# A change to a kernel

A Trainium2 kernel in raw Bass. Each change is traced through the code before it is run; then its result is given, and at the end why.

## The inputs

From the reference program:

~~~python
D_MODEL = 2048
BATCH = 1
SEQ = 128
DEPTH = 2
DEC_BATCH = 1
DEC_SEQ = 512
PAST_LEN = 128
GRID_W = 64
QBLOCK = 128
CHUNK = 128
ROPE_THETA = 10000.0
EPS = 1e-6
A_GROUPS = 8
A_GROUP_CH = 128
A_WIDTH = A_GROUPS * A_GROUP_CH
B_HEADS = 8
B_KV_HEADS = 2
B_HEAD_DIM = 128
B_GROUP = B_HEADS // B_KV_HEADS
B_WIDTH = B_HEADS * B_HEAD_DIM
B_KV_WIDTH = B_KV_HEADS * B_HEAD_DIM
IN0_WIDTH = 3 * A_WIDTH + 2 * B_WIDTH + 2 * B_KV_WIDTH
OUT0_WIDTH = A_WIDTH + B_WIDTH
C_HEADS = 16
C_QK_DIM = 64
C_V_DIM = 2 * C_QK_DIM
C_QK_WIDTH = C_HEADS * 2 * C_QK_DIM
C_V_WIDTH = C_HEADS * C_V_DIM
IN1_WIDTH = 2 * C_QK_WIDTH + 2 * C_V_WIDTH
LAMBDA_INIT_1 = 0.8 - 0.6 * math.exp(-0.3 * 1)
kernel_name = "hybrid_gmlp_gqa_diffattn_dit_step"
F32 = jnp.float32
_drawn_inputs = setup_inputs
def setup_inputs(seed: int = 0) -> dict:
    key = jax.random.key(seed)
    ks = jax.random.split(key, 32)
    D = D_MODEL
    def nrm(k, shape, s):
        return jax.random.normal(k, shape, F32) * s
    return {
        "x_prompt": nrm(ks[0], (BATCH, SEQ, D), 1.0),
        "x_sample": nrm(ks[1], (DEC_BATCH, DEC_SEQ, D), 1.0),
        "cache_k0": nrm(ks[2], (DEC_BATCH, PAST_LEN, B_KV_HEADS, B_HEAD_DIM), 1.0),
        "cache_v0": nrm(ks[3], (DEC_BATCH, PAST_LEN, B_KV_HEADS, B_HEAD_DIM), 1.0),
        "cache_k1": nrm(ks[4], (DEC_BATCH, PAST_LEN, C_HEADS, 2, C_QK_DIM), 1.0),
        "cache_v1": nrm(ks[5], (DEC_BATCH, PAST_LEN, C_HEADS, C_V_DIM), 1.0),
        "c": nrm(ks[6], (DEC_BATCH, D), 1.0),
        "c_ctx": nrm(ks[7], (D,), 1.0),
        "w_ada0": nrm(ks[8], (D, 3 * D), D ** -0.5),
        "b_ada0": nrm(ks[9], (3 * D,), 0.02),
        "norm_g0": 1.0 + nrm(ks[10], (D,), 0.02),
        "w_in0": nrm(ks[11], (D, IN0_WIDTH), D ** -0.5),
        "w_s0": nrm(ks[12], (A_GROUPS, CHUNK, CHUNK), CHUNK ** -0.5),
        "b_s0": nrm(ks[13], (A_GROUPS, CHUNK), 0.02),
        "q_norm_g0": 1.0 + nrm(ks[14], (B_HEAD_DIM,), 0.02),
        "k_norm_g0": 1.0 + nrm(ks[15], (B_HEAD_DIM,), 0.02),
        "w_out0": nrm(ks[16], (OUT0_WIDTH, D), OUT0_WIDTH ** -0.5),
        "w_ada1": nrm(ks[17], (D, 3 * D), D ** -0.5),
        "b_ada1": nrm(ks[18], (3 * D,), 0.02),
        "norm_g1": 1.0 + nrm(ks[19], (D,), 0.02),
        "w_in1": nrm(ks[20], (D, IN1_WIDTH), D ** -0.5),
        "lambda_q1": nrm(ks[21], (C_QK_DIM,), 0.1),
        "lambda_k1": nrm(ks[22], (C_QK_DIM,), 0.1),
        "lambda_q2": nrm(ks[23], (C_QK_DIM,), 0.1),
        "lambda_k2": nrm(ks[24], (C_QK_DIM,), 0.1),
        "subln_g1": 1.0 + nrm(ks[25], (C_V_DIM,), 0.02),
        "w_out1": nrm(ks[26], (C_V_WIDTH, D), C_V_WIDTH ** -0.5),
        "final_g": 1.0 + nrm(ks[27], (D,), 0.02),
    }
def setup_inputs(seed=0):
    import zlib
    import numpy as np
    out = dict(_drawn_inputs(seed))
    spreads = {}
    factors = {'cache_k0': 6.216,
     'cache_v0': 5.251,
     'norm_g0': 3.244,
     'b_s0': 6.481,
     'q_norm_g0': 8.0,
     'k_norm_g0': 2.832,
     'norm_g1': 3.269,
     'lambda_q1': 8.0,
     'lambda_k1': 8.0,
     'lambda_q2': 2.668,
     'subln_g1': 30.908,
     'final_g': 7.99,
     'cache_k1': 8.0,
     'cache_v1': 8.0}
    for name, (base, spread) in spreads.items():
        noise = np.random.default_rng([zlib.crc32(name.encode()), seed]).standard_normal(out[name].shape)
        drawn = base * np.exp(spread * noise) if base else spread * noise
        out[name] = jnp.asarray(drawn.astype(out[name].dtype))
    for name, factor in factors.items():
        out[name] = (out[name] * factor).astype(out[name].dtype)
    return out
~~~

## The kernel

This version passes the check below. Parts that the changes do not touch are left out, as marked.

~~~python
import math
from contextlib import ExitStack
import concourse.bass as bass
from concourse import mybir
F32 = mybir.dt.float32
F32R = mybir.dt.float32r
I32 = mybir.dt.int32
ACT = mybir.ActivationFunctionType
ALU = mybir.AluOpType
AX_X = mybir.AxisListType.X
P = 128
D = 2048
KT = D // P
NC = 512
TS, TT = 4, 5
NTOK = TT * P
EPS = 1e-6
UNITS = KT // 2
RAW = 4
ADA = 4
RING = 4
# ... lines 22 to 24 left out
W_CREDIT = RING
ACC_CREDIT = 1
N_SETUP = 3 + 4 + 1
LAMBDA_INIT = 0.8 - 0.6 * math.exp(-0.3)
N_ADA0 = 64
N_PAIRS = N_ADA0 // 2
COLUMNS_AFTER = {4 * m + 5: m for m in range(7)}
PROJECT_AFTER = {8 * b + 11 + x: 4 * b + x for b in range(3) for x in range(4)}
C_L0 = 0
C_P0 = C_L0 + 3
C_O0 = C_P0 + 8
C_L1 = C_O0 + 4
C_O1 = C_L1 + 16
# ... lines 38 to 47 stand in the diff
AFTER_GATE = 2
GATE_TILES = [1, 1, 1, 1, 1, 1, 1, 2, 1, 2, 1, 2, 1, 0, 0, 0]
SLOTS = KT * TT
# ... lines 51 to 70 left out
def chain(parts):
    for part in parts:
        yield from part
def kernel_program(nc, a, outs):
    L0, L1 = Layer(0, 8, 1, ORDER0), Layer(1, 16, 2, ORDER1)
    y_prompt, y_sample, new_k0, new_v0, new_k1, new_v1 = outs
    ctx = ExitStack()
    with ctx:
        def sb(name, shape, dt=F32):
# ... lines 80 to 87 stand in the diff
        w_hi = sb("w_hi", [P, RING, NC], F32R)
        w_lo = sb("w_lo", [P, RING, NC], F32R)
        stage = sb("stage", [P, TT, NC])
        tables = sb("tables", [P, 2 * TS * P])
        rope_c = tables[:, 0:TS * P]
        rope_s = tables[:, TS * P:2 * TS * P]
        consts = sb("consts", [P, 258])
# ... lines 95 to 97 left out
        vcol = sb("vcol", [P, P])
        ada_sum = sb("ada_sum", [P, 2, NC])
        rows = [ada_sum[:, n, :] for n in range(2)]
        cond = sb("cond", [P, 4 * KT])
        cond4 = cond[:, :].rearrange("p (k c) -> p k c", c=4)
        modcol = [sb(f"modcol{l}", [P, 32, 2]) for l in range(2)]
        gq = sb("gq", [P, P])
        gk = sb("gk", [P, P])
        gsub = sb("gsub", [P, P])
        bsT = sb("bsT", [P, 8])
        small = sb("small", [P, 96])
        work = sb("work", [P, 3 * D])
        taken = [0]
        def part(*shape):
            n = math.prod(shape)
            at = work[:, taken[0]:taken[0] + n]
            taken[0] += n
            return at if len(shape) == 1 else at.rearrange("p (a b) -> p a b", b=shape[1])
# ... lines 116 to 119 left out
        cv_in = part(P)
        rope_b = part(TS * P)
        weights = part(4, 640)
# ... lines 123 to 133 stand in the diff
                  raw[:, TT * NC:2 * TT * NC].rearrange("p (t n) -> p t n", t=TT),
                  blk[1], stage]
        x_old = blk[0]
        gate_b = work[:, 2 * TT * NC:(2 * TT + 2) * NC].rearrange("p (k n) -> p k n", k=2)
        gate_bias = rope_a[:, :]
        ws_t = sb("ws_t", [P, 1024])
        third = sb("third", [P, 640])
# ... lines 141 to 147 stand in the diff
        junk = wT[0][:, 0:2, :].rearrange("p k q -> p (k q)")
        ssq = sb("ssq", [P, 20])
        rstd = sb("rstd", [P, TT])
        sums = ssq[:, 0:10]
        inv_sums = ssq[:, 10:20]
        squares = [at.rearrange("p (t d) -> p t d", t=TT) for at in (weights[:, 0, :], ws_t[:, 0:640])]
        ps = ctx.enter_context(nc.psum_tensor("ps", [P, 8, NC], F32))
        TURN = 5
# ... lines 156 to 160 left out
        turned = ps[:, TURN:TURN + 2, :].rearrange("p a b -> p (a b)")[:, 0:NTOK]
        ADA0_ROW = 5
        x_square = [ps[:, 2 * n:2 * n + 2, :].rearrange("p a b -> p (a b)")[:, 0:NTOK] for n in range(2)]
        root_wide = x_square[0]
        def dram(name, shape):
            return nc.dram_tensor(name, shape, F32, kind="Internal").ap()
        z_d = [dram("z0", (11, P, TT, NC)), dram("z1", (16, P, TT, NC))]
        o_d = [dram("o0", (TT, P, D)), dram("o1", (TT, P, D))]
        kn_d = dram("kn", (L0.heads, P, P))
        x_d = dram("x1", (TT, P, D))
# ... lines 171 to 177 stand in the diff
        pool_passed = sem("pool_passed")
        w_hi_ready = sem("w_hi_ready")
        w_lo_ready = sem("w_lo_ready")
# ... lines 181 to 193 left out
        ada0_taken = sem("ada0_taken")
# ... lines 195 to 197 left out
        x0_in = [sem(f"x0_in{b}") for b in range(4)]
# ... lines 199 to 203 left out
        roots_wide = sem("roots_wide")
        sq_done = sem("sq_done")
# ... lines 206 to 212 left out
        turn_mid = sem("turn_mid")
# ... lines 214 to 234 left out
        class AttnSems:
            def __init__(self, l):
# ... lines 237 to 245 left out
                self.v_hi = s("v_hi")
# ... lines 247 to 254 left out
                self.o_done = s("o_done")
                self.o_stored = s("o_stored")
# ... lines 257 to 280 stand in the diff
                w_units[name] = a[name].rearrange("(u k p) n -> u p k n", k=2, p=P)
            return w_units[name][i]
        @block.sync
        def _(sp):
            def load_ada(part, tiles):
                m, name, col = part
                w = a[name].rearrange("(t p) n -> t p n", p=P)
                for kt in tiles:
                    if kt >= ADA or not isinstance(m, int) or m > 0:
# ... lines 290 to 322 stand in the diff
                     (bsT[:, :], a["spatial_bias"])]
            for n, name in enumerate(("lambda_q1", "lambda_k1", "lambda_q2", "lambda_k2")):
# ... lines 325 to 345 stand in the diff
                    sp.dma_start(*setup[x]).then_inc(setup_in, 16)
            def shift_scale(m):
# ... lines 348 to 359 stand in the diff
                load_chunk(i + C_P0, "w_in0", i * NC, ada=shift_scale(i + 2), tail=shift_scale(i + 1))
            load_chunk(C_P0 + 6, "w_in0", 6 * NC + 1536, ada=gate(0, 0), tail=shift_scale(7))
            load_chunk(C_P0 + 7, "w_in0", 7 * NC + 1536, tail=gate(0, 0))
            load_chunk(C_O0, "w_out0", 0)
            load_chunk(C_O0 + 1, "w_out0", NC, ada=gate(0, 1))
            with sp.Fori(2, 4) as j:
                load_chunk(j + C_O0, "w_out0", j * NC, ada=gate(0, j), tail=gate(0, j - 1))
            load_chunk(C_L1, "w_in1", 0, tail=gate(0, 3))
            load_chunk(C_L1 + 1, "w_in1", D, ada=gate(1, 0))
            load_chunk(C_L1 + 2, "w_in1", 2 * D, tail=gate(1, 0))
            with sp.Fori(1, 4) as g:
                for n in range(3):
                    load_chunk(g * 3 + (C_L1 + n), "w_in1", g * NC + n * D)
            with sp.Fori(0, 4) as i:
                load_chunk(i + (C_L1 + 12), "w_in1", i * NC + 3 * D)
            load_chunk(C_O1, "w_out1", 0)
            load_chunk(C_O1 + 1, "w_out1", NC, ada=gate(1, 1))
            with sp.Fori(2, 4) as j:
                load_chunk(j + C_O1, "w_out1", j * NC, ada=gate(1, j), tail=gate(1, j - 1))
            load_ada(gate(1, 3), range(12, 16))
            halves = raw[:, 0:2 * TT * NC].rearrange("p (j t n) -> p j t n", j=2, t=TT)
            for t in range(TT):
                y = y_sample[0][t * P:(t + 1) * P, :] if t < TS else y_prompt[0]
                sp.wait_ge(fin_ready, t + 1)
                sp.dma_start(y[:, 3 * NC:4 * NC], last_x[3][:, t, :]).then_inc(fin_stored, 16)
                sp.wait_ge(fin_scaled, t + 1)
                sp.dma_start(y[:, 2 * NC:3 * NC], last_x[2][:, t, :]).then_inc(fin_stored, 16)
                sp.dma_start(y[:, 0:2 * NC].rearrange("p (j n) -> p j n", j=2), halves[:, :, t, :]).then_inc(
                    fin_stored, 16)
        class Pace:
            def __init__(self, at, per):
                self.at, self.per = at, per
            def due(self, slot):
                return sum(1 for x in self.at if x == slot % self.per)
# ... lines 394 to 399 left out
        pace1g = Pace([x * 6 // 5 for x in AT1], SLOTS)
        def slot(F, b):
# ... lines 402 to 411 stand in the diff
                eng.wait_ge(w_used, c * 15 + (k + 1 + W_CREDIT))
            elif k == -1:
                eng.wait_ge(acc_ready, c * 5 + ACC_CREDIT)
            else:
                eng.wait_ge(w_used, (c - 1) * 15 + (KT + k + 1 + W_CREDIT))
        def attention_pe(pe, L, h, order=None, tiles=()):
# ... lines 418 to 424 left out
            def turn(q, blocks):
# ... lines 426 to 430 left out
                if q == (3 if tiles else 2) and L.n == 0:
                    pe.wait_ge(mod_free, 9 if isinstance(h, int) and h == 7 else h + 3)
                for n, src in enumerate(blocks):
                    last = nc.tensor.transpose(ps[:, bank, n * P:(n + 1) * P], src, ident)
# ... lines 435 to 460 left out
            for kind in order or L.order:
# ... lines 462 to 505 left out
                elif kind == "G":
# ... lines 507 to 509 left out
                    for g in range(4):
                        at = (half * 4 + g) * P
# ... lines 512 to 517 left out
        def _(pe):
            def feed_turn(F, kt):
                if kt % 4 == 0:
                    pe.wait_ge(src_ready, 4 * F + kt // 4 + 1)
                if kt > 0 and F % 2 == 0:
                    pe.wait_ge(turn_mid, 8 * F + kt)
# ... lines 524 to 529 left out
            def project_tile(c, n, kt, step=None, F=None):
                if F is not None:
                    pe.wait_ge(turn_free, 16 * F + kt + 1)
                pe.wait_ge(w_lo_ready, c * KT + (kt + 1))
# ... lines 534 to 545 left out
            def project_tiles(c, n, step):
                for t in range(TT):
                    for kt in range(BY_TILES, KT):
                        if t == 0:
                            pe.wait_ge(w_lo_ready, c * KT + (kt + 1))
# ... lines 551 to 576 left out
            def square_sums():
                pe.wait_ge(squares_summed, 1)
                for t in range(TT):
                    last = nc.tensor.matmul(ps[:, MOD_ROWS[0], 16 + t:17 + t], third[:, t * P:(t + 1) * P], ones[:, 0:1],
                                            start=True, stop=True)
                last.then_inc(sums_ready, 1)
            def spread_roots():
                pe.wait_ge(roots_ready, 1)
                for c0, c1 in ((0, TS * P), (TS * P, NTOK)):
                    last = nc.tensor.matmul(root_wide[:, c0:c1], ones, third[:, c0:c1], start=True, stop=True)
                last.then_inc(roots_wide, 1)
            def ada0_pair(i):
                m = i // 4
                if i % 4 == 0 and m >= 2:
                    pe.wait_ge(row_taken, m - 1)
                for u in (2 * i, 2 * i + 1):
                    wait_ada0_landed(pe, u)
# ... lines 594 to 600 stand in the diff
                pe.wait_ge(row_taken, m + 1)
                if m >= 2:
                    pe.wait_ge(ada0_read, m // 2)
                for x in range(4):
                    at = m % 2 * 8 + 2 * x
                    last = nc.tensor.matmul(ps[:, MOD_ROWS[0], at:at + 2], rows[m % 2][:, x * P:(x + 1) * P],
# ... lines 607 to 620 left out
            def finish_at(at, n, gate, step=None):
                def both(slot):
                    if slot == at:
# ... lines 624 to 632 left out
            def finish(steps):
                for _ in steps:
                    pass
            pe.sem_inc(w_used, W_CREDIT)
# ... lines 637 to 646 stand in the diff
                if i + 1 in PROJECT_AFTER:
                    project_tile(C_L0, 0, PROJECT_AFTER[i + 1], F=0)
            ada0_finish(7)
            for kt in range(12, KT):
                project_tile(C_L0, 0, kt, F=0)
            project_chunk(C_L0 + 1, 1)
            project_chunk(C_L0 + 2, 2, finish_at(2, 0, False))
            def pair0(i, pace, order=None, tiles=(), ada=True):
# ... lines 655 to 661 left out
                if not ada:
                    project_chunk(i + C_P0, i + 3, step)
                elif tiles:
# ... lines 665 to 670 left out
            pe.wait_ge(tables_in, 16 * 3)
# ... lines 672 to 703 left out
        def attention_act(act, L, h, order=None, last_head=False):
            s = S[L.n]
            NT, NS = L.n_turn, L.n_scores
            def turn(r, pieces):
                act.wait_ge(s.t_ready, h * NT + (r + 1))
                for (c0, c1), dst, *rows in pieces:
                    r0, r1, to, scale = rows or (0, P, 0, 1.0)
                    dst, src = dst[to:to + r1 - r0, :], ps[r0:r1, turn_bank(r), c0:c1]
# ... lines 712 to 716 left out
            def scores(n, u, src, width):
# ... lines 718 to 721 left out
                if L.maps == 2:
                    dst = (first_map, second_map)[m][u]
                else:
                    dst = weights[:, u, :] if u < TS else wts_p
                dst = dst[:, 0:width]
# ... lines 727 to 738 left out
            def value_hi():
                act.wait_ge(s.v_in, h * 32 + 32)
                nc.scalar.copy(vv[0][:, 0:TT, :], v_in[:, :, :])
                nc.scalar.copy(vv[0][:, TT, :], cv_in[:, :]).then_inc(s.v_hi, 1)
# ... lines 743 to 756 left out
            for kind in order or L.order:
# ... lines 758 to 766 left out
                elif kind == "S":
# ... lines 768 to 776 left out
                elif kind == "P":
                    width = 256 if p < 2 else P
                    act.wait_ge(s.pv_ready, h * 3 + (p + 1))
                    nc.scalar.copy(oT[:, 0:width], ps[:, TURN, 0:width]).then_inc(s.pv_copied, 1)
                    p += 1
                yield
        @block.scalar
        def _(act):
# ... lines 785 to 796 stand in the diff
                    if k < KT:
                        split_hi(c, k)
                    elif not last:
# ... lines 800 to 802 left out
            def evacuate(c, n, step=None):
                act.wait_ge(stage_free, n + 1)
                for t in range(TT):
                    act.wait_ge(acc_ready, c * 5 + (t + 1 + ACC_CREDIT))
                    nc.scalar.copy(stage[:, t, :], ps[:, t, :]).then_inc(acc_free, 1)
# ... lines 808 to 810 left out
            def evacuate_gate(c, n):
                act.wait_ge(stage_free, n + 1)
                for t in range(TT):
                    act.wait_ge(acc_ready, c * 5 + (t + 1 + ACC_CREDIT))
                    nc.scalar.activation(stage[:, t, :], ps[:, t, :], ACT.Tanh, scale=0.5).then_inc(tanh_done, 1)
            def feed_hi(F, kt):
                if F % 2 == 0:
                    act.wait_ge(turn_mid, 8 * F + kt + 1)
                    src = h5
                else:
                    act.wait_ge(turn_ready, 16 * F + (kt - 15))
                    src = turned
                nc.scalar.copy(hT_hi[:, kt, :], src).then_inc(turn_hi, 1)
            def feed_beside(F):
                return lambda kt: feed_hi(F, kt + FEED) if kt + FEED < KT else None
            def square_tile(n, m):
                act.drain()
                act.wait_ge(out_done, n * TT + m + 1)
                nc.scalar.activation(junk, stage[:, m, :], ACT.Square,
                                     accum_out=ssq[:, bass.ds((n % 4) * TT + m, 1)]).then_inc(sq_done, 1)
# ... lines 831 to 835 left out
            def finish(steps):
                for _ in steps:
                    pass
            act.wait_ge(columns_in, 16)
            nc.scalar.activation(small[:, 64:96], vcol[:, 0:32], ACT.Tanh, scale=0.5).then_inc(setup_act, 1)
            act.sem_inc(S[0].s_exp, 1)
# ... lines 842 to 856 stand in the diff
                for kt in range(4 * b, 4 * b + 4):
                    split_hi(C_L0, kt)
                for kt in range(4 * b, 4 * b + 4):
                    feed_hi(0, kt)
            for kt in range(AHEAD):
                split_hi(C_L0 + 1, kt)
            evacuate(C_L0, 0)
            with act.Fori(0, 2) as i:
                split_chunk(i + (C_L0 + 1))
                evacuate(i + (C_L0 + 1), i + 1)
# ... lines 867 to 1018 left out
        def attention_dve(dve, L, h, order=None, tiles=(), last_head=False, before=None):
            s = S[L.n]
            NT, NS = L.n_turn, L.n_scores
            def turn(r, pieces):
                dve.wait_ge(s.t_hi, h * NT + (r + 1))
                for (c0, c1), hi, lo, *rows in pieces:
                    r0, r1, to, scale = rows or (0, P, 0, 1.0)
                    lo, src, hi = lo[to:to + r1 - r0, :], ps[r0:r1, turn_bank(r), c0:c1], hi[r0:r1, :].bitcast(F32)
# ... lines 1027 to 1038 left out
            def combine(u):
                width = 640 if u < TS else P
                dst = first_map[u][:, 0:width]
# ... lines 1042 to 1050 left out
            def value_lo():
                dve.wait_ge(s.v_hi, h + 1)
# ... lines 1053 to 1057 left out
            def back(n, t0, count):
# ... lines 1059 to 1066 left out
                for k in range(count):
                    at = (t0 + k) * L.maps
# ... lines 1069 to 1091 left out
            for kind in order or L.order:
# ... lines 1093 to 1112 left out
                elif kind == "L":
                    for _ in spatial_norms[normed]:
                        pass
                    normed += 1
                elif kind == "G":
# ... lines 1118 to 1129 left out
                if before is not None and not 3 <= n <= 4 and not (kind == "T" and r == 4):
                    next(before, None)
                if b == 3 and L.n == 0:
                    for _ in next_norm:
                        pass
                    dve.drain().then_inc(s.o_done, 1)
                yield
        @block.vector
# ... lines 1138 to 1144 stand in the diff
                    k = kt + AHEAD
                    if k < KT:
                        split_lo(c, k)
                    elif not last:
# ... lines 1149 to 1151 left out
            def evacuate_gate(c, n, m):
                for t in range(TT):
                    dve.wait_ge(tanh_done, m * TT + (t + 1))
                    nc.vector.scalar_tensor_tensor(stage[:, t, :], stage[:, t, :], 1.0, ps[:, t, :], ALU.add,
                                                   ALU.mult).then_inc(acc_free, 1)
                dve.drain().then_inc(stage_full, 1)
            def ada_tile(m, kt):
                dve.drain()
                dve.wait_ge(ada_landed[kt % ADA], m * 16 * (KT // ADA) + 16 * (kt // ADA + 1))
                for k in range(2):
                    w, c = ada_raw[:, kt % ADA, :], cond[:, 4 * kt + 2 * k:4 * kt + 2 * k + 1]
# ... lines 1163 to 1176 left out
            def ada0_row(m):
                dve.wait_ge(ada0_taken, UNITS * (m + 1))
# ... lines 1179 to 1181 left out
            def ada0_columns(b):
                dve.wait_ge(ada0_done, 2 * b + 2)
                for m in range(2):
                    at = 4 * b + 16 * m
# ... lines 1186 to 1217 left out
            def feed_block(F, b):
# ... lines 1219 to 1224 left out
                else:
                    dve.wait_ge(o_in[b % 2], F // 2 * 32 + (b // 2 + 1) * 16)
                    dve.wait_ge(g_in, F // 2 * 64 + (b + 1) * 16)
                    nc.vector.scalar_tensor_tensor(x, stage[:, :, :] if b > 0 else blk[1], 0.5, x, ALU.mult, ALU.mult)
                dve.drain().then_inc(src_ready, 1)
            def feed_lo(F, kt):
                src = h5 if F % 2 == 0 else turned
                dve.wait_ge(turn_hi, 16 * F + kt + 1)
                nc.vector.tensor_tensor(hT_lo[:, kt, :], src, hT_hi[:, kt, :].bitcast(F32),
                                        ALU.subtract).then_inc(turn_free, 1)
            def feed_mid(F, k):
                dve.drain()
# ... lines 1237 to 1243 stand in the diff
            def feed_step(F, k):
                if k == 0:
# ... lines 1246 to 1256 left out
            def stepper(steps, pace, n=0, first=None, ada=None, tiles=EVEN_TILES, second=None):
                def beside(kt):
# ... lines 1259 to 1264 left out
                    if ada is not None:
                        at = sum(tiles[:kt])
# ... lines 1267 to 1272 left out
            dve.sem_inc(acc_free, 5)
            dve.sem_inc(mod_free, 1)
            for s in S:
                dve.sem_inc(s.t_free, 1)
                dve.sem_inc(s.w_ready, 1)
# ... lines 1278 to 1288 left out
            def add_square(kt):
                dve.drain()
                dve.wait_ge(sq_done, 4 * TT - KT + kt + 1)
                x = x_square[kt % 2]
                if kt == 0:
                    last = nc.vector.tensor_copy(third[:, :], x)
                else:
                    last = nc.vector.tensor_tensor(third[:, :], third[:, :], x, ALU.add)
# ... lines 1297 to 1299 left out
            def x0_roots():
# ... lines 1301 to 1304 left out
                nc.vector.tensor_tensor(third[:, :].rearrange("p (t q) -> p t q", t=TT),
                                        ident.unsqueeze(1).to_broadcast([P, TT, P]),
# ... lines 1307 to 1322 stand in the diff
                for k in range(2):
                    nc.vector.tensor_tensor(lam4[:, 2 * k, :], lam4[:, 2 * k, :], lam4[:, 2 * k + 1, :], ALU.mult)
                dve.drain()
                nc.vector.tensor_reduce(small[:, 8:10], lam4[:, :, :].rearrange("p (a b) d -> p a b d", b=2)[:, :, 0, :],
                                        AX_X, ALU.add)
                nc.vector.tensor_scalar(gsub[:, :], gsub[:, :], 1.0 - LAMBDA_INIT, None, ALU.mult)
                nc.vector.tensor_scalar(gq[:, :], gq[:, :], L0.scale, None, ALU.mult)
                dve.drain().then_inc(setup_dve, 1)
            def lambda_full():
                dve.wait_ge(setup_act, 2)
                nc.vector.tensor_tensor(small[:, 12:13], small[:, 11:12], small[:, 10:11], ALU.subtract)
                dve.drain()
                nc.vector.tensor_scalar(small[:, 12:13], small[:, 12:13], -LAMBDA_INIT, None, ALU.add)
            dve.wait_ge(consts_in, 16)
# ... lines 1337 to 1352 stand in the diff
                    feed_lo(0, kt)
            for kt in range(AHEAD):
                split_lo(C_L0 + 1, kt)
            split_chunk(C_L0 + 1, lambda kt: ada_tile(A1, kt))
# ... lines 1357 to 1363 left out
            split_chunk(C_L0 + 2, before_pairs)
            finish(first_norm)
            def pair0(i, pace, gate=False, order=None, tiles=(), last_head=False, ada=None):
# ... lines 1367 to 1370 left out
                elif not last_head:
                    first = lambda: ada_columns(i + 1, 1, i + 1)
                split_chunk(i + C_P0, stepper(steps, pace, first=first, ada=ada, second=second,
# ... lines 1374 to 1390 left out
            def gain(n, t):
                if t == 0:
                    dve.wait_ge(fg_in, 16 * 4)
                dve.wait_ge(sq_done, (n + 4) * TT + t + 1)
# ... lines 1395 to 1397 left out
            def add_old(n, t, full=True):
# ... lines 1399 to 1401 left out
                nc.vector.tensor_tensor(stage[:, t, :], stage[:, t, :], x_old[:, t, :], ALU.add).then_inc(out_done, 1)
# ... lines 1403 to 1406 left out
            def output(first, F, n0, m0, last):
# ... lines 1408 to 1418 left out
                def output_pair(j, last=False):
                    def beside(kt):
# ... lines 1421 to 1424 left out
                        at = sum(GATE_TILES[:kt])
# ... lines 1426 to 1432 left out
                    dve.wait_ge(sq_done, j * TT + (n0 * TT + 4 * TT))
# ... lines 1434 to 1439 left out
                for t in range(TT):
                    if last and t == TT - 1:
                        dve.wait_ge(sq_done, 4 * TT + (n0 + 3) * TT + t)
# ... lines 1443 to 1447 left out
                if not last:
                    dve.wait_ge(sq_done, 4 * TT + (n0 + 4) * TT)
                    row_norms()
                    return
                for t in range(TT):
                    if t == TT - 1:
                        dve.wait_ge(sq_done, 4 * TT + (n0 + 4) * TT)
# ... lines 1455 to 1485 left out
        def _(pool):
            def wait(s, value):
                pool.wait_ge(s, value)
                pool.sem_inc(pool_passed, 1)
            def z_at(l, i):
                return z_d[l][i] if isinstance(i, int) else z_d[l][bass.ds(i, 1)].squeeze(0)
            def load_qk(L, h):
# ... lines 1493 to 1501 left out
                for dst, src in ((q_in[:, :, :], q), (k_in[:, :, :], k), (ck_in[:, :], ck)):
                    pool.dma_start(dst, src).then_inc(s.qk_in, 16)
            def load_v(L, h):
# ... lines 1505 to 1511 left out
                for dst, src in ((v_in[:, :, :], v), (cv_in[:, :], cv)):
                    pool.dma_start(dst, src).then_inc(s.v_in, 16)
# ... lines 1514 to 1544 left out
            def store_head(L, h):
                wait(S[L.n].o_done, h + (1 if L.n == 0 else 2))
                at = h * P + (1024 if L.n == 0 else 0)
                pool.dma_start(o_d[L.n].rearrange("t p n -> p t n")[:, :, bass.ds(at, P)],
                               o_head[:, :, :]).then_inc(S[L.n].o_stored, 16)
            def free_head(L, h):
                wait(S[L.n].o_stored, h * 16 + 16)
                pool.sem_inc(S[L.n].o_free, 1)
            def store_stage(n, dst):
                wait(stage_full, n + 1)
                pool.dma_start(dst, stage[:, :, :]).then_inc(stage_stored, 16)
            def free_stage(n):
                wait(stage_stored, n * 16 + 16)
                pool.sem_inc(stage_free, 1)
# ... lines 1559 to 1570 left out
            pool.sem_inc(stage_free, 1)
            for s in S:
                pool.sem_inc(s.o_free, 1)
# ... lines 1574 to 1585 left out
            wait(tables_in, 16 * 3)
# ... lines 1587 to 1589 left out
            def pair0(i, tiles=(), hold=False):
# ... lines 1591 to 1594 left out
                if tiles:
                    store_spatial(tiles[0], sp_bufs[0])
                    wait(sp_stored, tiles[0] * 16 + 16)
                    pool.sem_inc(stage_free, 1)
# ... lines 1599 to 1611 left out
            def load_bias(l, j):
                pool.dma_start(gate_bias, a[f"b_ada{l}"][bass.ds(j * NC + 2 * D, NC)].unsqueeze(0)
                               .to_broadcast([P, NC])).then_inc(gb_in, 16)
# ... lines 1615 to 1620 left out
            def load_old(src, j):
                col = bass.ds(j * NC, NC)
                pool.dma_start(x_old[:, 0:TS, :], src[0][:, :, col]).then_inc(xo_in, 16)
                pool.dma_start(x_old[:, TS, :], src[1][:, col]).then_inc(xo_in, 16)
# ... lines 1625 to 1630 left out
            pool.sem_inc(stage_free, 1)
# ... lines 1632 to 1650 left out
            def results0():
                wait(kn_stored, 16 * 8)
                for t, n in ((rope_c, 0), (rope_s, 1)):
                    pool.dma_start(t[:, :], a["rope"][1, n]).then_inc(copied, 16)
# ... lines 1655 to 1657 left out
            def results1():
# ... lines 1659 to 1665 left out
                for j in range(4):
                    pool.dma_start(last_g[j], a["final_g"][j * NC:(j + 1) * NC].unsqueeze(0).to_broadcast([P, NC])).then_inc(
                        fg_in, 16)
            def output(l, F, n0, s0, src, dst):
# ... lines 1670 to 1678 left out
                dst = dst.rearrange("t p d -> p t d")
# ... lines 1680 to 1692 left out
                else:
# ... lines 1694 to 1696 left out
                    for k in range(2):
                        wait(w_lo_ready, C_END * KT - 2 + 2 * k)
# ... lines 1699 to 1754 left out
def shape_constants():
# ... lines 1756 to 1761 left out
    rope = np.zeros((2, 2, P, TS * P), np.float32)
# ... lines 1763 to 1777 left out
def column_inputs(inputs):
# ... lines 1779 to 1782 left out
    tokens = np.concatenate([np.asarray(inputs["x_sample"])[0], np.asarray(inputs["x_prompt"])[0]]).T
# ... lines 1784 to 1808 left out
~~~

## The check

Each version is built for the chip and then run in the instruction-level simulator with its race detector on. The run must end, and the outputs must be finite and agree with the reference within bounds. A version can fail by a data race, a semaphore race, a deadlock, NaN or inf, wrong values, a read of memory that it has not written, or a refusal by the build. The simulator fills memory that was never written with NaN and refuses most reads of bytes that still belong to an earlier tile. The race detector takes semaphore waits and drains, with what follows from them, as order. Queue order serves between TensorE's matmuls and transposes, except in the row-tile case below; on another engine it does not order a compute instruction's write after an earlier compute instruction's read, whatever the distance. It also counts as data races, when nothing orders them, two engines on one PSUM bank and 32-partition quadrant, reads included; two matmuls from different row tiles of one tiling mode into one bank and quadrant; and two Pool instructions in which different Q7 cores both read or both write the same 16 partitions, the cores being counted from each operand's start partition. A wait on an engine's compute instruction covers its earlier compute instructions. Most reads of SBUF or PSUM bytes last written under another tensor's name are refused, padding included.

## Change 1, to the kernel above

~~~diff
--- before.py
+++ after.py
@@ -38,10 +38,8 @@
 C_END = C_O1 + 4
 W_UNIT_AFTER = {16 * b + 7 + 4 * x: (2 * b + x,) for b in range(4) for x in range(2)}
 FIRST = [x for u in range(N_ADA0) for x in [("ada", u)] + [("w", j) for j in W_UNIT_AFTER.get(u + 1, ())]]
-ADA_B = [u for u in range(60) if u % 6 in (1, 3)]
-FIRST_A = [x for x in FIRST if x[0] == "w" or x[1] not in ADA_B]
-ADA_AT = {u: n for n, (kind, u) in enumerate(FIRST_A) if kind == "ada"}
-W_AT = [FIRST_A.index(("w", j)) for j in range(8)]
+RING0 = 15
+W_RING0 = 4
 A1, G0, G1 = 0, 8, 12
 EVEN_TILES = [1] * KT
 SPATIAL_TILES = [0, 2, 2, 1, 1, 0, 0, 0, 1, 1, 1, 1, 1, 1, 1, 1]
@@ -80,8 +78,16 @@
             return ctx.enter_context(nc.sbuf_tensor(name, shape, dt))
         def sem(name):
             return ctx.enter_context(nc.semaphore(name))
+        with nc.sbuf_tensor("x0_rows", [P, KT, NTOK], F32) as x0_rows, \
+                nc.sbuf_tensor("w_first", [P, 2 * UNITS, NC], F32) as w_first:
+            pass
+        hT_lo = sb("hT_lo", [P, KT, NTOK], F32R)
+        qT = [sb("qT_hi", [P, NTOK], F32R), sb("qT_lo", [P, NTOK], F32R)]
+        q_low = [sb("q_low_hi", [P, NTOK], F32R), sb("q_low_lo", [P, NTOK], F32R)]
+        kT = [sb("kT_hi", [P, NTOK + P], F32R), sb("kT_lo", [P, NTOK + P], F32R)]
+        vv = [sb("v_hi", [P, TT + 1, P], F32R), sb("v_lo", [P, TT + 1, P], F32R)]
+        wT = [sb("wT_hi", [P, 5, 256], F32R), sb("wT_lo", [P, 5, 256], F32R)]
         hT_hi = sb("hT_hi", [P, KT, NTOK], F32R)
-        hT_lo = sb("hT_lo", [P, KT, NTOK], F32R)
         raw = sb("w_raw", [P, 12 * NC])
         w_raw = raw[:, 0:RAW * 2 * NC].rearrange("p (i k n) -> p i k n", k=2, n=NC)
         ada_raw = raw[:, RAW * 2 * NC:(RAW * 2 + ADA) * NC].rearrange("p (i n) -> p i n", n=NC)
@@ -123,11 +129,6 @@
         o_head = part(TT, P)
         wts_p = part(P)
         rope_a = sb("rope_a", [P, TS * P])
-        qT = [sb("qT_hi", [P, NTOK], F32R), sb("qT_lo", [P, NTOK], F32R)]
-        q_low = [sb("q_low_hi", [P, NTOK], F32R), sb("q_low_lo", [P, NTOK], F32R)]
-        kT = [sb("kT_hi", [P, NTOK + P], F32R), sb("kT_lo", [P, NTOK + P], F32R)]
-        vv = [sb("v_hi", [P, TT + 1, P], F32R), sb("v_lo", [P, TT + 1, P], F32R)]
-        wT = [sb("wT_hi", [P, 5, 256], F32R), sb("wT_lo", [P, 5, 256], F32R)]
         oT = sb("oT", [P, 256])
         blk = [work[:, n * TT * NC:(n + 1) * TT * NC].rearrange("p (t n) -> p t n", t=TT) for n in range(2)]
         last_x = [raw[:, 0:TT * NC].rearrange("p (t n) -> p t n", t=TT),
@@ -141,7 +142,6 @@
         first_map = [weights[:, u, :] for u in range(TS)] + [wts_p]
         second_map = [third] * TS + [ws_t[:, 640:768]]
         last_g = [rope_c[:, :], rope_s[:, :], ws_t[:, 0:NC], ws_t[:, NC:2 * NC]]
-        last_x0 = ada_raw.rearrange("p i n -> p (i n)")
         sp_bufs = [stage[:, 0:4, :].rearrange("p t n -> p (t n)"), work[:, 0:D]]
         h5 = work[:, 5120:5120 + NTOK]
         lam4 = work[:, 5760:6016].rearrange("p (n d) -> p n d", n=4)
@@ -171,7 +171,9 @@
         x2_d = dram("x2", (TT, P, D))
         w_landed = [sem(f"w_landed{i}") for i in range(RAW)]
         raw_taken = sem("raw_taken")
-        spare_landed = [sem(f"spare_landed{i}") for i in range(2)]
+        ada0_landed = [sem(f"ada0_landed{i}") for i in range(RING0)]
+        w_first_in = [sem(f"w_first_in{j}") for j in range(UNITS)]
+        roots_copied = sem("roots_copied")
         tables_in = sem("tables_in")
         ada_landed = [sem(f"ada_landed{i}") for i in range(ADA)]
         ada_taken = sem("ada_taken")
@@ -257,24 +259,16 @@
                 self.o_free = s("o_free")
         S = [AttnSems(0), AttnSems(1)]
         block = ctx.enter_context(nc.Block())
-        spare = [at[:, :].rearrange("p (k n) -> p k n", n=NC) for at in (ws_t, tables)]
-        x0_blocks = [work[:, 0:4 * NTOK], work[:, 4 * NTOK:8 * NTOK], stage[:, :, :].rearrange("p t n -> p (t n)")]
-        def x0_at(kt):
-            if kt < 12:
-                at = x0_blocks[kt // 4][:, kt % 4 * NTOK:(kt % 4 + 1) * NTOK]
-            elif kt < 15:
-                at = last_x0[:, (kt - 12) * NTOK:(kt - 11) * NTOK]
-            else:
-                return rope_a[:, :], last_x0[:, 3 * NTOK:3 * NTOK + P]
-            return at[:, 0:TS * P], at[:, TS * P:NTOK]
-        def ada0_buffer(u):
-            return spare[ADA_B.index(u) % 2] if u in ADA_B else w_raw[:, ADA_AT[u] % RAW, :, :]
+        def pair_of_tiles(at):
+            return at.rearrange("p (k n) -> p k n", n=NC)
+        ring0 = ([pair_of_tiles(work[:, n * 2 * NC:(n + 1) * 2 * NC]) for n in range(4)]
+                 + [w_raw[:, i, :, :] for i in range(RAW)]
+                 + [ada_raw[:, 2 * n:2 * n + 2, :] for n in range(2)]
+                 + [pair_of_tiles(tables[:, :]), pair_of_tiles(ws_t[:, :])]
+                 + [stage[:, 2 * n:2 * n + 2, :] for n in range(2)]
+                 + [pair_of_tiles(work[:, 8 * NC:10 * NC])])
         def wait_ada0_landed(eng, u):
-            if u in ADA_B:
-                b = ADA_B.index(u)
-                eng.wait_ge(spare_landed[b % 2], 16 * (b // 2 + 1))
-            else:
-                eng.wait_ge(w_landed[ADA_AT[u] % RAW], 16 * (ADA_AT[u] // RAW + 1))
+            eng.wait_ge(ada0_landed[u % RING0], 16 * (u // RING0 + 1))
         w_units = {}
         def unit(name, i):
             if name not in w_units:
@@ -290,33 +284,26 @@
                         sp.wait_ge(ada_taken, m * KT + (kt + 1 - ADA))
                         sp.sem_inc(raw_taken, 1)
                     sp.dma_start(ada_raw[:, kt % ADA, :], w[kt][:, bass.ds(col, NC)]).then_inc(ada_landed[kt % ADA], 16)
-            def wait_raw_taken(at):
-                held, v = FIRST_A[at]
-                if held == "w":
-                    sp.wait_ge(w_lo_ready, C_L0 * KT + 2 * v + 2)
-                else:
-                    sp.wait_ge(ada0_taken, v + 1)
-                sp.sem_inc(raw_taken, 1)
             def load_chunk(c, name, col, ada=None, tail=None):
                 for i in range(UNITS):
                     if isinstance(c, int) and c == C_L0 + 1 and i < RAW:
-                        wait_raw_taken(len(FIRST_A) - RAW + i)
+                        sp.wait_ge(ada0_taken, N_ADA0 - RING0 + i + 1)
                     else:
                         sp.wait_ge(w_lo_ready, c * KT + (2 * i + 2 - 2 * RAW))
-                        sp.sem_inc(raw_taken, 1)
+                    sp.sem_inc(raw_taken, 1)
                     sp.dma_start(w_raw[:, i % RAW, :, :], unit(name, i)[:, :, bass.ds(col, NC)]).then_inc(
                         w_landed[i % RAW], 16)
+                    if isinstance(c, int) and c == C_L0 + 1 and i == 1:
+                        load_tables()
                     if i < 2 and tail is not None:
                         load_ada(tail, (12 + 2 * i, 13 + 2 * i))
                     if i >= 2 and ada is not None:
                         load_ada(ada, (2 * i - 4, 2 * i - 3))
             sp.dma_start(vcol[:, :], a["columns"]).then_inc(columns_in, 16)
             sp.dma_start(consts[:, :], a["layout"]).then_inc(consts_in, 16)
-            for b in range(3):
-                sp.dma_start(x0_blocks[b], a["tokens"][:, b * 4 * NTOK:(b + 1) * 4 * NTOK]).then_inc(x0_in[b], 16)
-            for dst, c0, c1 in ((last_x0[:, 0:3 * NTOK], 12 * NTOK, 15 * NTOK), (rope_a[:, :], 15 * NTOK, 15 * NTOK + TS * P),
-                                (last_x0[:, 3 * NTOK:3 * NTOK + P], 15 * NTOK + TS * P, 16 * NTOK)):
-                sp.dma_start(dst, a["tokens"][:, c0:c1]).then_inc(x0_in[3], 16)
+            for b in range(4):
+                sp.dma_start(x0_rows[:, 4 * b:4 * b + 4, :].rearrange("p k t -> p (k t)"),
+                             a["tokens"][:, b * 4 * NTOK:(b + 1) * 4 * NTOK]).then_inc(x0_in[b], 16)
             setup = [(gq[:, :], a["q_norm_g0"].unsqueeze(0).to_broadcast([P, P])),
                      (gk[:, :], a["k_norm_g0"].unsqueeze(0).to_broadcast([P, P])),
                      (gsub[:, :], a["subln_g1"].unsqueeze(0).to_broadcast([P, P])),
@@ -325,21 +312,15 @@
                 setup.append((lam4[:, n, :], a[name].unsqueeze(0).to_broadcast([P, 64])))
             setup_at = {n: (n - 2,) for n in range(2, 10)}
             for n, (kind, u) in enumerate(FIRST):
-                if kind == "ada" and u in ADA_B:
-                    b = ADA_B.index(u)
-                    if b >= 2:
-                        sp.wait_ge(ada0_taken, ADA_B[b - 2] + 1)
+                if kind == "ada":
+                    if u >= RING0:
+                        sp.wait_ge(ada0_taken, u - RING0 + 1)
                         sp.sem_inc(raw_taken, 1)
-                    dst, landed = spare[b % 2], spare_landed[b % 2]
-                else:
-                    at = FIRST_A.index((kind, u))
-                    if at >= RAW:
-                        wait_raw_taken(at - RAW)
-                    dst, landed = w_raw[:, at % RAW, :, :], w_landed[at % RAW]
-                if kind == "ada":
+                    dst, landed = ring0[u % RING0], ada0_landed[u % RING0]
                     m, i = u // UNITS, u % UNITS
                     name, col = "w_ada0", (m // 2 + m % 2 * 4) * NC
                 else:
+                    dst, landed = w_first[:, 2 * u:2 * u + 2, :], w_first_in[u]
                     name, i, col = "w_in0", u, 4096
                 sp.dma_start(dst, unit(name, i)[:, :, col:col + NC]).then_inc(landed, 16)
                 for x in setup_at.get(n, ()):
@@ -348,12 +329,11 @@
                 return m + A1, "w_ada1", m * NC
             def gate(l, j):
                 return j + (G0, G1)[l], f"w_ada{l}", j * NC + 2 * D
-            sp.wait_ge(ada0_taken, N_ADA0)
-            sp.sem_inc(raw_taken, 1)
-            for dst, src in ((rope_c, a["rope"][0, 0]), (rope_s, a["rope"][0, 1]), (ws_t[:, :], a["spatial_weights"])):
-                sp.dma_start(dst, src).then_inc(tables_in, 16)
-            sp.wait_ge(turn_mid, KT)
-            sp.sem_inc(raw_taken, 1)
+            def load_tables():
+                sp.wait_ge(ada0_taken, N_ADA0)
+                sp.sem_inc(raw_taken, 1)
+                for dst, src in ((rope_c, a["rope"][0, 0]), (rope_s, a["rope"][0, 1]), (ws_t[:, :], a["spatial_weights"])):
+                    sp.dma_start(dst, src).then_inc(tables_in, 16)
             load_chunk(C_L0 + 1, "w_in0", 3072, ada=shift_scale(0))
             load_chunk(C_L0 + 2, "w_in0", 3584, ada=shift_scale(1), tail=shift_scale(0))
             with sp.Fori(0, 6) as i:
@@ -402,10 +382,10 @@
             return blk[(b + (F == 2)) % 2]
         def block_tile(F, b, t):
             return slot(F, b)[:, t, :]
-        def w_at(c, kt):
+        def w_from(c, kt):
             if isinstance(c, int) and c == C_L0:
-                return W_AT[kt // 2] % RAW
-            return kt // 2 % RAW
+                return w_first[:, kt, :]
+            return w_raw[:, kt // 2 % RAW, kt % 2, :]
         def wait_slot_used(eng, c, kt):
             k = kt - RING
             if k >= 0:
@@ -594,7 +574,7 @@
                 for j in range(4):
                     kt = i % 4 * 4 + j
                     last = nc.tensor.matmul(ps[32 * j:32 * j + 32, ADA0_ROW + m % 2, :], oT[:, 2 * kt:2 * kt + 32],
-                                            ada0_buffer(2 * i + j // 2)[:, j % 2, :], start=(i % 4 == 0), stop=(i % 4 == 3))
+                                            ring0[(2 * i + j // 2) % RING0][:, j % 2, :], start=(i % 4 == 0), stop=(i % 4 == 3))
                     if j % 2 == 1:
                         last.then_inc(ada0_taken, 1)
             def ada0_finish(m):
@@ -637,10 +617,11 @@
             pe.sem_inc(acc_ready, ACC_CREDIT)
             pe.wait_ge(consts_in, 16)
             pe.wait_ge(setup_dve, 1)
-            square_sums()
             for i in range(N_PAIRS):
                 ada0_pair(i)
-                if i == 1:
+                if i == 3:
+                    square_sums()
+                if i == 5:
                     spread_roots()
                 if i + 1 in COLUMNS_AFTER:
                     ada0_finish(COLUMNS_AFTER[i + 1])
@@ -785,12 +766,11 @@
             def split_hi(c, kt):
                 i = kt // 2
                 if isinstance(c, int) and c == C_L0:
-                    act.wait_ge(w_landed[W_AT[i] % RAW], 16 * (W_AT[i] // RAW + 1))
+                    act.wait_ge(w_first_in[i], 16)
                 else:
-                    act.wait_ge(w_landed[i % RAW],
-                                (c - C_L0) * 16 * (UNITS // RAW) + 16 * (i // RAW + 1 + len(ADA_AT) // RAW))
+                    act.wait_ge(w_landed[i % RAW], (c - C_L0 - 1) * 16 * (UNITS // RAW) + 16 * (i // RAW + 1))
                 wait_slot_used(act, c, kt)
-                nc.scalar.copy(w_hi[:, kt % RING, :], w_raw[:, w_at(c, kt), kt % 2, :]).then_inc(w_hi_ready, 1)
+                nc.scalar.copy(w_hi[:, kt % RING, :], w_from(c, kt)).then_inc(w_hi_ready, 1)
             def split_chunk(c, beside=None, last=False):
                 for kt in range(KT):
                     k = kt + AHEAD
@@ -842,15 +822,15 @@
             act.sem_inc(S[1].s_exp, 1)
             def square_x(kt):
                 if kt % 4 == 0:
-                    act.wait_ge(x0_in[kt // 4], 48 if kt == 12 else 16)
+                    act.wait_ge(x0_in[kt // 4], 16)
                 if kt >= 2:
                     act.wait_ge(square_taken, kt - 1)
-                for x, (c0, c1) in zip(x0_at(kt), ((0, TS * P), (TS * P, NTOK))):
-                    last = nc.scalar.activation(x_square[kt % 2][:, c0:c1], x, ACT.Square)
-                last.then_inc(sq_done, 1)
+                nc.scalar.activation(x_square[kt % 2], x0_rows[:, kt, :], ACT.Square).then_inc(sq_done, 1)
             act.sem_inc(sq_done, 4 * TT - KT)
             for kt in range(KT):
                 square_x(kt)
+            act.wait_ge(roots_wide, 1)
+            nc.scalar.copy(third[:, :], root_wide).then_inc(roots_copied, 1)
             act.wait_ge(setup_dve, 2)
             nc.scalar.activation(small[:, 10:12], small[:, 8:10], ACT.Exp).then_inc(setup_act, 1)
             for b in range(4):
@@ -1138,7 +1118,7 @@
         def _(dve):
             def split_lo(c, kt):
                 dve.wait_ge(w_hi_ready, c * KT + (kt + 1))
-                nc.vector.tensor_tensor(w_lo[:, kt % RING, :], w_raw[:, w_at(c, kt), kt % 2, :],
+                nc.vector.tensor_tensor(w_lo[:, kt % RING, :], w_from(c, kt),
                                         w_hi[:, kt % RING, :].bitcast(F32), ALU.subtract).then_inc(w_lo_ready, 1)
             def split_chunk(c, beside=None, last=False):
                 for kt in range(KT):
@@ -1237,7 +1217,7 @@
                 if F > 0:
                     dve.wait_ge(turn_ready, 16 * F + (k - 15))
                 for cond, (c0, c1) in enumerate(((0, TS * P), (TS * P, NTOK))):
-                    nc.vector.tensor_scalar(h5[:, c0:c1], turned[:, c0:c1] if F > 0 else x0_at(k)[cond],
+                    nc.vector.tensor_scalar(h5[:, c0:c1], turned[:, c0:c1] if F > 0 else x0_rows[:, k, c0:c1],
                                             modcol[F // 2][:, 16 + k, cond:cond + 1],
                                             modcol[F // 2][:, k, cond:cond + 1], ALU.mult, ALU.add)
                 dve.drain().then_inc(turn_mid, 1)
@@ -1307,16 +1287,9 @@
                                         rstd[:, :].unsqueeze(2).to_broadcast([P, TT, P]), ALU.mult)
                 dve.drain().then_inc(roots_ready, 1)
             def x0_norm(b):
-                if b < 3:
-                    parts = [(x0_blocks[b], 4)]
-                else:
-                    parts = [(last_x0[:, 0:3 * NTOK], 3)]
-                for x, n in parts:
-                    x = x.rearrange("p (k t) -> p k t", k=n)
-                    nc.vector.tensor_tensor(x, x, root_wide.unsqueeze(1).to_broadcast([P, n, NTOK]), ALU.mult)
-                if b == 3:
-                    for x, (c0, c1) in zip(x0_at(15), ((0, TS * P), (TS * P, NTOK))):
-                        nc.vector.tensor_tensor(x, x, root_wide[:, c0:c1], ALU.mult)
+                dve.drain()
+                x = x0_rows[:, 4 * b:4 * b + 4, :]
+                nc.vector.tensor_tensor(x, x, third[:, :].unsqueeze(1).to_broadcast([P, 4, NTOK]), ALU.mult)
                 dve.drain().then_inc(src_ready, 1)
             def lambda_sums():
                 dve.wait_ge(setup_in, 16 * N_SETUP)
@@ -1337,16 +1310,17 @@
             for kt in range(KT):
                 add_square(kt)
             x0_roots()
-            lambda_sums()
-            dve.wait_ge(roots_wide, 1)
+            dve.wait_ge(roots_copied, 1)
             for b in range(4):
                 x0_norm(b)
-            lambda_full()
-            for b in range(4):
                 ada0_row(2 * b)
+                if b == 0:
+                    lambda_sums()
                 for kt in range(4 * b, 4 * b + 4):
                     split_lo(C_L0, kt)
                 ada0_row(2 * b + 1)
+                if b == 0:
+                    lambda_full()
                 ada0_columns(b)
                 for kt in range(4 * b, 4 * b + 4):
                     feed_mid(0, kt)
~~~

### Trace

1. The hunks, in order.
- Constants: ADA_B, FIRST_A, ADA_AT and W_AT go; RING0 = 15 and W_RING0 come.
- Allocation: `x0_rows` and `w_first` are opened and closed. hT_lo, qT, q_low, kT, vv and wT then take SBUF ahead of hT_hi, and their later allocation and `last_x0` go.
- Semaphores: `ada0_landed`, `w_first_in` and `roots_copied` replace `spare_landed`.
- Buffers: ring0 has 15 places in work, w_raw, ada_raw, tables, ws_t and stage.
- sync: raw waits, token loads, the FIRST loop, `load_tables` moved into chunk C_L0+1.
- `w_from` replaces `w_at`.
- PE: ring0 operand; square_sums after i == 3 and spread_roots after i == 5.
- ACT: split_hi waits, square_x, and a copy of `root_wide` into `third`.
- DVE: split_lo, feed_mid, x0_norm from `third`, and lambda_sums/lambda_full moved into the b loop.

2. Do the two short-lived tensors match what is placed over them? x0_rows takes 16*640*4 = 40960 bytes per partition, and hT_lo takes the same. w_first takes 16*512*4 = 32768. qT 5120, q_low 5120, kT 6144, vv 6144 and wT 10240 sum to 32768. With reuse of the freed space in order, hT_lo[kt] lies on x0_rows[kt], and hT_hi starts beyond both.

3. Can hT_lo overwrite x0_rows early? feed_mid(0,kt) reads x0_rows[kt] and ends in `dve.drain().then_inc(turn_mid, 1)`. feed_hi waits `turn_mid, 8 * F + kt + 1`, and feed_lo waits `turn_hi, 16 * F + kt + 1` before it writes hT_lo[kt]. ACT's square of the same tile is counted by sq_done, which add_square waits for. For kt = 0, 7 and 15 the write covers only its own tile. This closes.

4. Is w_first read under its own name? The DMA of unit u writes tiles 2u and 2u+1 and increments `w_first_in[u]` by 16. split_hi waits `act.wait_ge(w_first_in[i], 16)`, and split_lo waits w_hi_ready. qT to wT are attention operands, whose first results follow projections that need the splits of C_L0. Some of those lines are left out, but nothing printed writes them earlier.

5. Does ring0 overlap h5 or lam4? Its work places cover columns 0 to 4095 and 4096 to 5119. h5 starts at 5120 and lam4 at 5760. Each ring place holds 1024 columns. Reuse at u = 15 waits `ada0_taken, 1`, and u = 63 waits 49, which matches place 63 % 15 = 3, last used by u = 48. The landed count for u = 63 is 16*(4+1) = 80, the fifth load of place 3. Counts agree.

6. Are the w_raw counts right without the old first loads? C_L0+1 gives (c - C_L0 - 1)*32 + 16*(i//4+1): 16 for i = 0..3, 32 for i = 4..7. Those semaphores now receive only load_chunk loads. Its first four loads wait for ada0_taken 50, 51, 52 and 53. The last users of ring places 4..7, which are w_raw 0..3, are u = 49..52, needing 50..53. That agrees.

7. Does the moved root path still move forward? On PE, i = 0..3 run `ada0_pair(i)`; m is 0, so no row_taken wait is met. After i = 3 square_sums waits `squares_summed, 1`, which DVE can supply from add_square with ACT's squares. Then sums_ready lets x0_roots finish and increment `roots_ready`.

8. Next on PE is i = 4. ada0_pair(4) has m = 1 and its `m >= 2` wait is skipped. The first tests after it are `if i == 3`, `if i == 5` and `if i + 1 in COLUMNS_AFTER`. COLUMNS_AFTER is `{4 * m + 5: m ...}`, so 5 maps to m = 0, and i + 1 = 5 calls ada0_finish(0). Its first line is `pe.wait_ge(row_taken, m + 1)`, thus row_taken >= 1.

9. Who raises row_taken to 1 for that wait? ada0_finish reads `rows[m % 2]`, the row that ada0_row(m) takes out of PSUM after `dve.wait_ge(ada0_taken, UNITS * (m + 1))`. ada0_row's remaining lines are left out, but the two PE waits (m - 1 before reusing a bank, m + 1 before reading the row) fit one increment per ada0_row. ada0_row(0) is called only in the b loop, after x0_norm(0).

10. Can DVE reach ada0_row(0)? After x0_roots it meets `dve.wait_ge(roots_copied, 1)` and stands there. ACT increments roots_copied after `act.wait_ge(roots_wide, 1)` and the copy of root_wide. roots_wide comes only from spread_roots, which PE issues at i == 5, after the ada0_finish(0) of i = 4. Each engine runs its own stream in order, so the wait at i = 4 holds back everything after it.

11. The loop is therefore PE at row_taken >= 1, DVE at roots_copied >= 1, ACT at roots_wide >= 1, and PE again. In the version before, spread_roots came at i == 1, ahead of the first ada0_finish, and that removed the loop. Could something else supply row_taken? A preset would let PE read a row before it is written, and no printed line makes one.

12. Do other engines break it? sync keeps loading until u = 25 needs ada0_taken 11. PE has finished pairs 0..4, so ada0_taken is 10, and sync stops as well. sync never increments any of the three semaphores of the loop.

13. Is anything met sooner? `third` is read by square_sums and spread_roots before ACT overwrites it, and roots_wide orders that. square_x's PSUM output and square_taken keep their order. The cycle lies in the setup, holds on every schedule, and no earlier fault was found. The forecast is a hang with PE at i = 4, DVE at roots_copied and ACT at roots_wide; the remaining uncertainty is the left-out body of ada0_row.

Verdict before the run: it deadlocks (chance of passing: 4 in 100).

### Result

The version deadlocked.

~~~text
DeadlockException: Deadlock detected!
simulate(): machine quiescent with 23 timeline(s) still parked — deadlock:
  Core 0: PE waits for DVE, DVE waits for ACT, ACT waits for PE.
  The program has branches, so an instruction said to be still to come may never run.
  Core 0: PE is stuck at I-1870 (Matmult, kernel.py:586): row_taken (Sem154) is 0 and must be >= 1. DVE I-12265 (TensorCopy, kernel.py:1161) would add 1, but comes 3 instructions after I-12261, where DVE is stuck; 7 more instructions would add to it.
  Core 0: DVE is stuck at I-12261 (Drain, just before kernel.py:1292): roots_copied (Sem128) is 0 and must be >= 1. ACT I-9348 (TensorCopy, kernel.py:833) would add 1, but ACT is stuck at it.
  Core 0: ACT is stuck at I-9348 (TensorCopy, kernel.py:833): roots_wide (Sem164) is 0 and must be >= 1. PE I-1882 (Matmult, kernel.py:566) would add 1, but comes 10 inst
~~~

## Trying a fix

Steps 8 to 11 found this. PE's row_taken 0, DVE's roots_copied 0 and ACT's roots_wide 0 are their three waits; the last line is cut. The line `if i == 5:` sets it off; the repair tried issues spread_roots before ada0_finish(0) at i == 4.

~~~diff
--- before.py
+++ after.py
@@ -622,5 +622,5 @@
                 if i == 3:
                     square_sums()
-                if i == 5:
+                if i == 3:
                     spread_roots()
                 if i + 1 in COLUMNS_AFTER:
~~~

At i == 3 PE issues square_sums, then spread_roots, before any row_taken wait. DVE supplies roots_ready before it waits for roots_copied, so ACT can copy and DVE can reach ada0_row(0), whose count 8 the four pairs have supplied. No count or space changes. The roots_ready wait also orders the reads of the sums before ada0_finish(0). The risk is a fault in the new buffers that the hang hid. Chance of passing: 82 in 100.

The patched version passed the check.

The pass confirms that issuing `spread_roots()` at i == 3 cures the hang and that no other fault shows; the patched version was not run on a chip. It gives up pairs 4 and 5, which the change had put between `square_sums()` and `spread_roots()`. Moving `square_sums()` to i == 1 would put two pairs between them again (not run). The forecast's order for the reads of the sums rests partly on left-out lines of `x0_roots`.

## Why change 1 failed

The rule is the code's own: each engine runs its stream in order, and a semaphore wait ends only when the semaphore has reached its value.

The earlier kernel held the same `row_taken` wait. It was safe there because `spread_roots()` came at i == 1, ahead of the first finish.

A chip would hang too. The Trainium skill's architecture overview gives each engine its own instruction stream, synchronised only through semaphores, and its page on debugging hangs names an unsatisfiable set of waits as a cause.

The trace in hindsight. The trace's forecast was right, by the true cause. Steps 8 and 10 decided it: they place the finish at i = 4 ahead of the spread at i == 5.

Recounted and holding: 32768 bytes for qT to wT, 80 for u = 63, thresholds 50 to 53, and `ada0_taken` 10 against the 11 that u = 25 needs.

Steps 9 and 11 rested on the left-out body of `ada0_row` and on no left-out line making a preset. The message settles both: the semaphore had no preset, and a DVE TensorCopy still to come would add the 1. Step 2 assumed how freed space is reused, and step 4 rested on left-out attention lines. The deadlock does not test these, but the patched version keeps that layout and passed. The trace named no second fault, and the patched version showed none.

To carry over. When a change moves a producer later in one engine's loop, list every wait that engine meets before the new place. Follow each one through the other engines to see whether its increment needs that producer.
